# A change to a kernel

A Trainium2 kernel in Tile. Each change is traced through the code before it is run; then its result is given, and at the end why.

## The inputs

From the reference program:

~~~python
D_MODEL = 1024
BATCH = 1
SEQ = 256
DEPTH = 1
HEAD_DIM = 64
ROT_DIM = HEAD_DIM // 4
ROPE_THETA = 500000.0
QBLK = 128
DA_HEADS = 4
DA_V_DIM = 2 * HEAD_DIM
DA_QK_W = DA_HEADS * 2 * HEAD_DIM
DA_V_W = DA_HEADS * DA_V_DIM
DIL_PAIRS = ((128, 1), (512, 4), (2048, 16))
DIL_GROUPS = len(DIL_PAIRS)
DIL_HEADS = 8
DIL_W = DIL_HEADS * HEAD_DIM
IN_COLS = 2 * DA_QK_W + DA_V_W + 3 * DIL_GROUPS * DIL_W + 2 * D_MODEL
N_EXPERTS = 32
TOP_K = 4
D_FF = D_MODEL
SWIGLU_ALPHA = 1.702
SWIGLU_LIMIT = 7.0
MOE_BLK = 128
DN_ALPHA = (2 * DEPTH) ** 0.25
DN_BETA = (8 * DEPTH) ** -0.25
EPS = 1e-5
kernel_name = "hybrid_diffattn_dilated_moe_deepnorm"
_drawn_inputs = setup_inputs
def setup_inputs(seed: int = 0) -> dict:
    key = jax.random.key(seed)
    ks = jax.random.split(key, 24)
    f32 = jnp.float32
    L = DEPTH
    def nrm(k, shape, scale):
        return jax.random.normal(k, shape, f32) * scale
    return {
        "x": nrm(ks[0], (BATCH, SEQ, D_MODEL), 1.0),
        "w_in": nrm(ks[1], (L, D_MODEL, IN_COLS), D_MODEL ** -0.5),
        "b_gate": nrm(ks[2], (L, 2 * D_MODEL), 0.02),
        "lam_q1": nrm(ks[3], (L, HEAD_DIM), 0.1),
        "lam_k1": nrm(ks[4], (L, HEAD_DIM), 0.1),
        "lam_q2": nrm(ks[5], (L, HEAD_DIM), 0.1),
        "lam_k2": nrm(ks[6], (L, HEAD_DIM), 0.1),
        "subln_g": 1.0 + nrm(ks[7], (L, DA_V_DIM), 0.02),
        "w_oa": nrm(ks[8], (L, DA_V_W, D_MODEL), DA_V_W ** -0.5),
        "w_ob": nrm(ks[9], (L, DIL_W, D_MODEL), DIL_W ** -0.5),
        "w_o": nrm(ks[10], (L, D_MODEL, D_MODEL), DN_BETA * D_MODEL ** -0.5),
        "ln1_g": 1.0 + nrm(ks[11], (L, D_MODEL), 0.02),
        "ln1_b": nrm(ks[12], (L, D_MODEL), 0.02),
        "w_router": nrm(ks[13], (L, D_MODEL, N_EXPERTS), D_MODEL ** -0.5),
        "b_router": nrm(ks[14], (L, N_EXPERTS), 0.01),
        "w_gu": nrm(ks[15], (L, N_EXPERTS, D_MODEL, 2 * D_FF), D_MODEL ** -0.5),
        "b_gu": nrm(ks[16], (L, N_EXPERTS, 2 * D_FF), 0.02),
        "w_down": nrm(ks[17], (L, N_EXPERTS, D_FF, D_MODEL), DN_BETA * D_FF ** -0.5),
        "b_down": nrm(ks[18], (L, N_EXPERTS, D_MODEL), 0.02),
        "ln2_g": 1.0 + nrm(ks[19], (L, D_MODEL), 0.02),
        "ln2_b": nrm(ks[20], (L, D_MODEL), 0.02),
    }
def setup_inputs(seed=0):
    import zlib
    import numpy as np
    out = dict(_drawn_inputs(seed))
    spreads = {}
    factors = {'b_gate': 7.744,
     'lam_q1': 4.492,
     'lam_k1': 3.65,
     'lam_q2': 8.0,
     'subln_g': 5.358,
     'b_router': 4.492,
     'b_gu': 8.0,
     'b_down': 6.44,
     'ln2_g': 2.835,
     'ln2_b': 2.949}
    for name, (base, spread) in spreads.items():
        noise = np.random.default_rng([zlib.crc32(name.encode()), seed]).standard_normal(out[name].shape)
        drawn = base * np.exp(spread * noise) if base else spread * noise
        out[name] = __import__('jax').numpy.asarray(drawn.astype(out[name].dtype))
    for name, factor in factors.items():
        out[name] = (out[name] * factor).astype(out[name].dtype)
    return out
~~~

## The kernel

This version passes the check below. Parts that the changes do not touch are left out, as marked.

~~~python
from contextlib import ExitStack
import concourse.bass as bass
import concourse.tile as tile
from concourse import mybir
from concourse._compat import with_exitstack
F32 = mybir.dt.float32
F32R = mybir.dt.float32r
BF = mybir.dt.bfloat16
I32 = mybir.dt.int32
U32 = mybir.dt.uint32
AF = mybir.ActivationFunctionType
OP = mybir.AluOpType
AX = mybir.AxisListType
PSUM = bass.MemoryType.PSUM
T = 256
D = 1024
NE = 32
ALPHA = 2.0 ** 0.25
EPS = 1e-5
LAMBDA_INIT = 0.2
NEG = -1e30
TWO = {6: 2, 12: 3, 18: 4, 24: 5}
SCHED = [(0, 1), (1, 1)]
for _i in range(2, NE):
    SCHED.append((TWO[_i], 2) if _i in TWO else (_i + 4 - sum(p < _i for p in TWO), 1))
NST = 2
LATE = 20
AHEAD, PITCH = 3, 11
PARTS = (1, 4, 7, 8, 9, 11, 12)
FILLS = [(5, 6, 1), (7, 6, 1), (11, 7, 2), (12, 3, 2), (13, 2, 2), (13, 6, 1), (15, 3, 1), (18, 2, 2), (18, 5, 2)]
DIL = [(9, 5, "s00"), (9, 7, "s01"), (10, 0, "n00"), (10, 1, "s10"), (10, 2, "n01"), (10, 3, "s11"), (10, 4, "t0"),
       (10, 5, "n10", "u0"), (10, 6, "s20"), (10, 7, "n11"), (11, 0, "t1"), (11, 1, "u1", "s21"), (11, 2, "n20"),
       (11, 3, "s30"), (11, 4, "n21"), (11, 5, "s31"), (11, 6, "n30"), (11, 7, "n31"), (12, 2, "o0"), (12, 3, "t2"),
       (12, 4, "u2", "o1"), (12, 5, "t3"), (12, 6, "u3", "o2"), (12, 7, "o3")]
ORDER = [list(range(8)) + [8, 10, 9, 11], list(range(12))]
C_ID, C_IO = 0, 128
C_KEY, C_POS, C_CAP, C_IOE, C_FOLD = 256, 288, 320, 352, 384
C_KEYC, C_ECOL, C_NH = 416, 417, 418
NCONST = 419
C_TRI, C_CC, C_SS = 0, 128, 160
NFIRST = 192
@with_exitstack
def layer(ctx: ExitStack, tc: tile.TileContext, x_tok, x_t, wmix, b_gate, lam, subln, ln, lnc, w_r, b_r, *rest):
    nc = tc.nc
    EW, (b_down, consts, first, masks, out) = rest[:12], rest[12:]
    def bcast(ap):
        return bass.AP(tensor=ap.tensor, offset=ap.offset, ap=[[0, 128]] + [list(a) for a in ap.ap])
    cp = ctx.enter_context(tc.tile_pool(name="cp", bufs=1, side="left"))
    ringa = ctx.enter_context(tc.tile_pool(name="ringa", bufs=6, side="left"))
    xp = ctx.enter_context(tc.tile_pool(name="xp", bufs=1, side="right"))
    gp = ctx.enter_context(tc.tile_pool(name="gp", bufs=1, side="right"))
    xt = ringa.tile([128, 8, T], F32, tag="slot", name="xt")
    chunk0 = [ringa.tile([128, 2064], F32, tag="slot", name="w") for _ in range(2)]
    for k0, k1 in ((0, 1), (1, 2), (2, 4), (4, 6), (6, 8)):
        nc.sync.dma_start(xt[:, k0:k1], x_t[:, k0:k1])
        nc.sync.dma_start(chunk0[k0 // 4][:, k0 % 4 * 512:(k0 % 4 + k1 - k0) * 512], wmix[0, :, k0 * 512:k1 * 512])
    x1 = xp.tile([128, 2, D], F32)
    def wchunk(i):
        if i == 0:
            return chunk0
        w = [ringa.tile([128, 2064], F32, tag="slot", name="w") for _ in range(2)]
        for h in range(2):
            nc.sync.dma_start(w[h][:, 0:2048], wmix[i, :, h * 2048:h * 2048 + 2048])
        return w
    wch = {0: wchunk(0), 1: wchunk(1)}
    cst = cp.tile([128, NCONST], F32)
    nc.sync.dma_start(cst, consts)
    ident = cst[:, C_ID:C_ID + 128]
    mhalf = cst[:, C_NH:C_NH + 1]
    lrow = cp.tile([32, 128], F32)
    nc.sync.dma_start(lrow, ln)
    tri = cp.tile([128, 128], BF)
    ones = cp.tile([128, 128], BF)
    man = ctx.enter_context(tc.manual_schedule())
    nc.vector.memset(ones, 1.0)
    mix = ExitStack()
    att = ExitStack()
    mp = mix.enter_context(tc.tile_pool(name="mp", bufs=1, side="right"))
    ws = mix.enter_context(tc.tile_pool(name="ws", bufs=4, side="right"))
    att2 = ExitStack()
    early = ctx.enter_context(tc.tile_pool(name="ringe", bufs=2, side="left"))
    ap = att.enter_context(tc.tile_pool(name="ap", bufs=1, side="left"))
    sc = att2.enter_context(tc.tile_pool(name="sc", bufs=2, side="right"))
    ps1s = ExitStack()
    ps1 = ps1s.enter_context(tc.tile_pool(name="ps1", bufs=1, space=PSUM))
    cs1 = ap.tile([128, NFIRST], F32)
    nc.sync.dma_start(cs1, first)
    msk = ap.tile([128, 896], F32)
    nc.sync.dma_start(msk, masks)
    lamt = ap.tile([128, 4, 64], F32, name="lamt")
    slg = ap.tile([128, 128], F32, name="slg")
    nc.sync.dma_start(lamt.rearrange("p a d -> p (a d)"), bcast(lam))
    nc.sync.dma_start(slg, bcast(subln))
    def small(shape, name):
        return ws.tile(shape, F32, name=name, bufs=1)
    wr = small([128, 8, NE], "wr")
    brow = small([128, NE], "brow")
    csr = small([128, NE], "csr")
    wrg = small([128, 8, NE], "wrg")
    lg = small([128, 2, NE], "lg")
    lts = small([128, 128], "lts")
    eq = small([128, 2, 4, NE], "eq")
    bc = mp.tile([128, D], F32, tag="bc", name="bgate")
    def slots8(names, n):
        return [mp.tile([128, 2064], F32R, tag=f"a{i}", name=x)[:, 0:2048].rearrange("p (k t) -> p k t", k=n)
                for i, x in enumerate(names)]
    xh, xl = slots8(("xh", "xl"), 8)
    def split(h, l, src):
        nc.scalar.copy(h, src)
        nc.vector.tensor_tensor(l, src, h.bitcast(F32), op=OP.subtract)
    warm = ps1.tile([128, 128], F32, tag="s", name="warm", bufs=2)
    for i in range(31):
        nc.tensor.matmul(warm, ones, ones, start=i == 0, stop=i == 30)
    lsum = cp.tile([128, 4], F32)
    waiting = []
    def step(f):
        f()
        for d in waiting:
            d[0] -= 1
        due = [d for d in waiting if d[0] <= 0]
        waiting[:] = [d for d in waiting if d[0] > 0]
        for d in due:
            d[1]()
    def later(delay, f):
        waiting.append([delay, f])
    def drain():
        while waiting:
            waiting.pop(0)[1]()
    CH = [0, 1, 2, 3, 4, 6, 7, 9, 10, 5, 8, 11, 12, 16, 13, 14, 15, 17, 18, 19]
    SEQ = []
    for i in CH:
        SEQ += [(i, k, 0) for k in range(8)] if i < 16 else [(i, k, c) for c in range(2) for k in range(4)]
    parts, made = {}, [0]
    def fresh():
        h = ws.tile([128, 512], F32R, tag="wh", name="wh")
        l = ws.tile([128, 512], F32R, tag="wl", name="wl")
        return h, l
    def ahead(n):
        while made[0] < min(n, len(SEQ)):
            i, k, c = SEQ[made[0]]
            made[0] += 1
            if i == 0:
                split(xh[:, k], xl[:, k], xt[:, k])
            if (i, c) == (19, 0):
                if k % 2 == 0:
                    w3.append(gp.tile([128, 2, 2, 512], F32R, tag=f"g{2 + k // 2}", name="w3"))
                hl = w3[-1][:, k % 2, 0], w3[-1][:, k % 2, 1]
            else:
                hl = fresh()
            if i < 16:
                src = wch[i][k // 4][:, k % 4 * 512:k % 4 * 512 + 512]
            else:
                src = wch[i][c][:, k * 512:k * 512 + 512]
            split(*hl, src)
            parts[i, k, c] = hl
    w3 = []
    def tile_of(x, t):
        return x[..., t * 128:t * 128 + 128]
    def turn_of(x, t):
        return x[:, t:T:2]
    def classes(x):
        return x.rearrange("p (t c i) -> p c i t", t=2, c=4)
    def three(o, ah, al, hl, k, t, first, last, of=tile_of):
        h, l = of(ah[:, k], t), of(al[:, k], t)
        n = 0
        for o in o if isinstance(o, tuple) else (o,):
            cs = slice(n, n + o.shape[1])
            n = cs.stop
            nc.tensor.matmul(o, h, hl[0][:, cs], start=first, stop=False)
            nc.tensor.matmul(o, h, hl[1][:, cs], start=False, stop=False)
            nc.tensor.matmul(o, l, hl[0][:, cs], start=False, stop=last)
    def run(i, k, c, acc, ah, al, ka, first, last, of=tile_of):
        p = CH.index(i)
        s_ = SEQ.index((i, k, c)) % 8
        if s_ == (1 if p else 5) and p + 2 < len(CH):
            wch[CH[p + 2]] = wchunk(CH[p + 2])
        ahead(8 * p + s_ + 1 + AHEAD)
        def f():
            for t in range(2):
                three(acc[t], ah, al, parts[i, k, c], ka, t, first, last, of)
        step(f)
        for hook in hooks.get((p, s_), ()):
            hook()
    hooks = {}
    def at(p, s_, f):
        hooks.setdefault((p, s_), []).append(f)
    def proj(i, of=turn_of):
        acc = [ps1.tile([128, 512], F32, tag="acc", name="acc", bufs=4) for _ in range(2)]
        for k in range(8):
            run(i, k, 0, acc, xh, xl, k, k == 0, k == 7, of)
        return acc
    def proj_qk(i):
        acc = proj(i)
        stage[0] += 1
        q = qs[:, stage[0] % 2]
        for t in range(2):
            nc.scalar.copy(q[:, t], acc[t])
        qv = q.rearrange("p t (h e) -> p t h e", e=64)
        qT = ap.tile([128, 4, T], F32, tag="qkT", name="qT", bufs=6)
        def flip(t):
            p = ps1.tile([128, 4, 128], F32, tag="tp", name="tp", bufs=2)
            for c in range(4):
                nc.tensor.transpose(p[:, c], q[:, t, c * 128:c * 128 + 128], ident)
            nc.vector.tensor_copy(qT[:, :, t * 128:t * 128 + 128], p)
        for t in range(2):
            ra = ap.tile([128, 8, 16], F32, tag="ra", name="ra", bufs=2)
            rb = ap.tile([128, 8, 16], F32, tag="rb", name="rb", bufs=2)
            cc = cs1[:, C_CC + 16 * t:C_CC + 16 * t + 16][:, None, :].to_broadcast([128, 8, 16])
            s0 = cs1[:, C_SS + 16 * t:C_SS + 16 * t + 8][:, None, :].to_broadcast([128, 8, 8])
            s1 = cs1[:, C_SS + 16 * t + 8:C_SS + 16 * t + 16][:, None, :].to_broadcast([128, 8, 8])
            nc.gpsimd.tensor_tensor(ra, qv[:, t, :, 0:16], cc, op=OP.mult)
            nc.gpsimd.tensor_tensor(rb[:, :, 0:8], qv[:, t, :, 8:16], s0, op=OP.mult)
            nc.gpsimd.tensor_tensor(rb[:, :, 8:16], qv[:, t, :, 0:8], s1, op=OP.mult)
            nc.gpsimd.tensor_tensor(qv[:, t, :, 0:16], ra, rb, op=OP.add)
            later(3 + 2 * t, lambda t=t: flip(t))
        return qT
    def proj_v(i):
        acc = proj(i)
        v = vs[:, i > 2]
        for t in range(2):
            nc.scalar.copy(v[:, t], acc[t])
        return v
    def proj_vc(i, g):
        acc = proj(i, tile_of)
        for t in range(2):
            for u in range(2):
                def out(t=t, u=u):
                    nc.scalar.copy(vc[g * 64:g * 64 + 64, 2 * t + u], acc[t][u * 64:u * 64 + 64])
                later(1 + t, out) if t else out()
    def y_tile(i):
        return gp.tile([128, 2, 4, T], F32R, tag=f"g{i}", name=f"y{i}")
    ya, yb = y_tile(0), []
    qs = gp.tile([128, 2, 2, 512], F32, tag="g1", name="qs")
    vs = gp.tile([128, 2, 2, 512], F32, tag="g2", name="vs")
    stage = [0]
    vc = gp.tile([128, 4, 512], F32, tag="g3", name="vc")
    gates = []
    neglam = lsum[:, 3:4]
    def lambdas():
        scr = ap.tile([128, 64], F32, tag="ya", name="scr", bufs=2)
        for j in range(2):
            nc.vector.tensor_tensor_reduce(scr, lamt[:, 2 * j], lamt[:, 2 * j + 1], scale=1.0, scalar=0.0,
                                           op0=OP.mult, op1=OP.add, accum_out=lsum[:, j:j + 1])
        nc.scalar.activation(lsum[:, 0:2], lsum[:, 0:2], AF.Exp)
        nc.vector.tensor_scalar(lsum[:, 2:3], lsum[:, 0:1], lsum[:, 1:2], LAMBDA_INIT, op0=OP.subtract, op1=OP.add)
        nc.vector.tensor_scalar(neglam, lsum[:, 2:3], -1.0, None, op0=OP.mult)
        nc.vector.tensor_scalar(slg, slg, 1.0 - LAMBDA_INIT, None, op0=OP.mult)
        nc.vector.tensor_copy(tri, cs1[:, C_TRI:C_TRI + 128])
    def head(h):
        e = sc.tile([128, 2, 384], F32, tag="e", name="e", bufs=2)
        st = sc.tile([128, 16], F32, tag="st", name="st")
        of, MASK = (slice(0, 128), slice(128, 384)), (msk[:, 256:384], msk[:, 0:256])
        def scores(c):
            s = ps1.tile([128, 384], F32, tag="s", name="s", bufs=2)
            rs = slice(c * 64, c * 64 + 64)
            for t in range(2):
                nc.tensor.matmul(s[:, of[t]], tile_of(qa[rs, h], t), ka[rs, h, 0:128 + 128 * t], start=True, stop=True)
            for t in range(2):
                i = 2 * c + t
                nc.vector.tensor_tensor_reduce(e[:, c, of[t]], s[:, of[t]], MASK[t], scale=1.0, scalar=-3e38,
                                               op0=OP.add, op1=OP.max, accum_out=st[:, i:i + 1])
            nc.vector.tensor_scalar(st[:, 4 + 2 * c:6 + 2 * c], st[:, 2 * c:2 * c + 2], -0.125, None, op0=OP.mult)
            for t in range(2):
                i = 2 * c + t
                nc.scalar.activation(e[:, c, of[t]], e[:, c, of[t]], AF.Exp, bias=st[:, 4 + i:5 + i], scale=0.125,
                                     accum_out=st[:, 8 + i:9 + i])
        def difference():
            nc.vector.reciprocal(st[:, 12:16], st[:, 8:12])
            nc.vector.tensor_scalar(st[:, 14:16], st[:, 14:16], neglam, None, op0=OP.mult)
            for t in range(2):
                nc.vector.tensor_scalar(e[:, 1, of[t]], e[:, 1, of[t]], st[:, 14 + t:15 + t], None, op0=OP.mult)
                nc.vector.scalar_tensor_tensor(e[:, 0, of[t]], e[:, 0, of[t]], st[:, 12 + t:13 + t], e[:, 1, of[t]],
                                               op0=OP.mult, op1=OP.add)
        aT = sc.tile([128, 3, 128], F32, tag="pT", name="aT", bufs=2)
        yn = ap.tile([128, 2, 128], F32, tag="ya", name="yn", bufs=2)
        sq = sc.tile([128, 8], F32, tag="sq", name="sq")
        o = []
        def flip():
            p = ps1.tile([128, 3, 128], F32, tag="tp", name="tp", bufs=2)
            for k in range(3):
                nc.tensor.transpose(p[:, k], e[:, 0, k * 128:k * 128 + 128], ident)
            nc.scalar.copy(aT, p)
        def values():
            o.append(ps1.tile([128, 2, 128], F32, tag="s", name="o", bufs=2))
            for t in range(2):
                for k in range(1 + t):
                    nc.tensor.matmul(o[0][:, t], aT[:, t + k], va[:, k, h * 128:h * 128 + 128], start=k == 0, stop=k == t)
            for t in range(2):
                nc.scalar.activation(yn[:, t], o[0][:, t], AF.Square, accum_out=sq[:, t:t + 1])
        def norm():
            nc.vector.tensor_scalar(sq[:, 2:4], sq[:, 0:2], 1.0 / 128, EPS, op0=OP.mult, op1=OP.add)
            nc.gpsimd.tensor_tensor(sq[:, 4:6], sq[:, 2:4], mhalf.to_broadcast([128, 2]), op=OP.pow)
        def scaled():
            for t in range(2):
                nc.vector.scalar_tensor_tensor(yn[:, t], o[0][:, t], sq[:, 4 + t:5 + t], slg, op0=OP.mult, op1=OP.mult)
        def back():
            p = ps1.tile([128, 2, 128], F32, tag="tp", name="tp", bufs=2)
            for t in range(2):
                nc.tensor.transpose(p[:, t], yn[:, t], ident)
            split(ya[:, 0, h], ya[:, 1, h], p.rearrange("p a b -> p (a b)"))
        scores(0)
        for n, f in zip(PARTS, (lambda: scores(1), difference, flip, values, norm, scaled, back)):
            later(n, f)
    A = (ringa, "slot")
    G = [(gp, f"g{i}") for i in range(4)]
    SLOTS = ["e"] * 2 + ["b"] * 4 + ["c"] * 2 + [G[0], A, A, G[1], A, A, "d1", A, A, G[2], G[3], "d0", "d2"]
    NS = len(SLOTS)
    ITEMS = [(j, c) for j in range(NE) for c in ORDER[j >= LATE]]
    NORM = next(i for i in range(12 * (NE - 4), len(ITEMS)) if i % NS == SLOTS.index(G[0]))
    ITEMS.insert(NORM, "norm")
    chunks, src = {}, {}
    def slot(i, n):
        if i >= NORM + NS:
            i = NORM + 1 + (i - NORM - NS) % (NS - 1)
        s_ = SLOTS[i % NS]
        pool, tag = (rings[s_], "slot") if isinstance(s_, str) else s_
        return pool.tile([128, 2064], F32, tag=tag, name="w")[:, 0:n]
    def sources(j, idx):
        if j < NST:
            return [e[j] for e in EW]
        e = bass.ds(nc.sync.value_load(idx, min_val=0, max_val=NE - 1), 1)
        return [w[e].rearrange("o p f -> (o p) f") for w in EW]
    filled, rings, ring = [0], {"e": early}, ExitStack()
    def pool(name, bufs, side, st=ring):
        return st.enter_context(tc.tile_pool(name=name, bufs=bufs, side=side, reuse_waits="tile"))
    def scores_done():
        att.close()
        rings["b"] = pool("ringb", 4, "left")
    def fill():
# ... lines 330 to 337 left out
        if c == 0:
            src[j] = sources(j, order[0:1, j:j + 1] if j >= NST else None)
        n = 2048 if c else 2064
        w = slot(i, n)
        if j == NE - 1 and c > 9:
            for h in range(2):
                nc.sync.dma_start(w[:, h * 1024:h * 1024 + 1024].rearrange("p (k n) -> p k n", k=4),
                                  src[j][10 + h].rearrange("p (k n) -> p k n", k=4)[:, :, (c - 10) * 256:(c - 9) * 256])
        else:
            nc.sync.dma_start(w, src[j][c])
        chunks[j, c] = w
    at(11, 7, scores_done)
    for p, s_, n in FILLS:
        at(p, s_, lambda n=n: [fill() for _ in range(n)])
    qa = proj_qk(0)
    ka = proj_qk(1)
    at(2, 2, lambdas)
    va = proj_v(2)
    OFE = (slice(0, 256), slice(256, 640))
    def dilated_s(c, t):
        if t == 0:
            dil[c] = (sc.tile([128, 2, 640], F32, tag="e", name="ed", bufs=2),
                      sc.tile([128, 16], F32, tag="std", name="std", bufs=3))
        e, st = dil[c]
        n = 128 + 128 * t
        ss = [ps1.tile([128, n + 128], F32, tag="s", name="s", bufs=2) for _ in range(2)]
        for j in range(2):
            rs = slice(j * 64, j * 64 + 64)
            nc.tensor.matmul(ss[j][:, 0:n], tile_of(qg[0][rs, c], t), kg[0][rs, c, 0:n], start=True, stop=True)
            for g in range(2):
                for q in range(4):
                    nc.tensor.matmul(ss[j][32 * q:32 * q + 32, n + 64 * g:n + 64 * g + 64],
                                     qg[1 + g][rs, c, t * 128 + 32 * q:t * 128 + 32 * q + 32],
                                     classes(kg[1 + g][rs, c])[:, q], start=True, stop=True)
        for j in range(2):
            i = 2 * t + j
            x = e[:, j, OFE[t]]
            nc.vector.tensor_tensor_reduce(x, ss[j], msk[:, 256 + OFE[t].start:256 + OFE[t].stop], scale=1.0, scalar=-3e38,
                                           op0=OP.add, op1=OP.max, accum_out=st[:, i:i + 1])
            nc.vector.tensor_scalar(st[:, 4 + i:5 + i], st[:, i:i + 1], -0.125, None, op0=OP.mult)
            nc.scalar.activation(x, x, AF.Exp, bias=st[:, 4 + i:5 + i], scale=0.125, accum_out=st[:, 8 + i:9 + i])
    def dilated_n(c, t):
        e, st = dil[c]
        nc.vector.reciprocal(st[:, 12 + 2 * t:14 + 2 * t], st[:, 8 + 2 * t:10 + 2 * t])
        for j in range(2):
            nc.vector.tensor_scalar(e[:, j, OFE[t]], e[:, j, OFE[t]], st[:, 12 + 2 * t + j:13 + 2 * t + j], None,
                                    op0=OP.mult)
    def flips(c, js, ks):
        p = ps1.tile([128, len(js), len(ks), 128], F32, tag="tp", name="tp", bufs=2)
        for i, j in enumerate(js):
            for u, k in enumerate(ks):
                nc.tensor.transpose(p[:, i, u], dil[c][0][:, j, k * 128:k * 128 + 128], ident)
        to = dil[c, "T"][:, js[0]:js[-1] + 1, ks[0]:ks[-1] + 1]
        if js == (1,):
            nc.vector.tensor_copy(to, p)
        else:
            nc.scalar.copy(to, p)
    def dilated_t(c):
        dil[c, "T"] = sc.tile([128, 2, 5, 128], F32, tag="pT", name="eT", bufs=2)
        flips(c, (0, 1), (0, 1))
        flips(c, (0,), (2, 3, 4))
    def dilated_u(c):
        flips(c, (1,), (2, 3, 4))
    def dilated_o(c):
        eT = dil[c, "T"]
        if not c:
            yb.append(y_tile(1))
        o = ps1.tile([128, 2, 128], F32, tag="s", name="o", bufs=2)
        cs = [slice(c * 128 + j * 64, c * 128 + j * 64 + 64) for j in range(2)]
        for q in range(4):
            for j in range(2):
                nc.tensor.matmul(o[j * 64:j * 64 + 64, :, 32 * q:32 * q + 32], vc[:, q, cs[j]],
                                 eT[:, j, 1:5:3, 32 * q:32 * q + 32], start=q == 0, stop=False, skip_group_check=True)
        for t, k, m in ((0, 0, 0), (1, 0, 2), (1, 1, 3)):
            for j in range(2):
                nc.tensor.matmul(o[j * 64:j * 64 + 64, t], vg[:, k, cs[j]], eT[:, j, m], start=False, stop=m == 3,
                                 skip_group_check=True)
        split(yb[0][:, 0, c], yb[0][:, 1, c], o.rearrange("p a b -> p (a b)"))
    dilated = {"s": dilated_s, "n": dilated_n, "t": dilated_t, "u": dilated_u, "o": dilated_o}
    lncol = cp.tile([128, 2, 8], F32, name="lncol")
    def inputs():
        nc.sync.dma_start(bc, bcast(b_gate[0:D]))
        nc.sync.dma_start(x1, x_tok)
        nc.sync.dma_start(wr, w_r)
        nc.sync.dma_start(lncol, lnc)
        nc.sync.dma_start(brow, bcast(b_r))
    def router_sums():
        nc.gpsimd.tensor_tensor(wrg, wr, lncol[:, 0][:, :, None].to_broadcast([128, 8, NE]), op=OP.mult)
        p = ps1.tile([2, NE], F32, tag="s", name="gb", bufs=2)
        for k in range(8):
            nc.tensor.matmul(p, lncol[:, :, k], wr[:, k], start=k == 0, stop=k == 7)
        gb = small([2, NE], "gb")
        nc.vector.tensor_copy(gb, p)
        def rows():
            p = ps1.tile([128, 2, NE], F32, tag="s", name="bw", bufs=2)
            for i in range(2):
                nc.tensor.matmul(p[:, i], ident[0:2, i:i + 1].to_broadcast([2, 128]), gb, start=True, stop=True)
            nc.vector.tensor_scalar(csr, p[:, 0], -1.0, None, op0=OP.mult)
            nc.vector.tensor_tensor(brow, brow, p[:, 1], op=OP.add)
        later(2, rows)
    qg, kg, dil = [], [], {}
    for h in range(4):
        later(1 + PITCH * h, lambda h=h: head(h))
    at(6, 2, inputs)
    at(8, 2, router_sums)
    for p, s_, *what in DIL:
        at(p, s_, lambda what=what: [dilated[w[0]](*[int(a) for a in w[1:]]) for w in what])
    for g in range(3):
        qg.append(proj_qk(3 + 3 * g))
        kg.append(proj_qk(4 + 3 * g))
    vg = proj_v(5)
    proj_vc(8, 0)
    def proj_gate(g, bc):
        acc = proj(12 + g)
        if not g:
            gates.extend(gp.tile([128, 4, 512], F32, tag=f"g{i + 2}", name=f"gates{i}") for i in range(2))
        for t in range(2):
            to = acc[t] if g == 1 else gates[t][:, g]
            nc.vector.tensor_tensor(to, acc[t], bc[:, (g % 2) * 512:(g % 2) * 512 + 512], op=OP.add)
            nc.scalar.activation(to, to, AF.Tanh, scale=0.5)
        if g == 1:
            for t in range(2):
                y = gates[t][:, 1]
                nc.vector.scalar_tensor_tensor(y, acc[t], 1.0, y, op0=OP.add, op1=OP.mult)
    def accs():
        a = [[ps1.tile([128, 512], F32, tag="acc", name="acc", bufs=4) for _ in range(2)] for _ in range(2)]
        return [[a[c][t] for c in range(2)] for t in range(2)]
    m = [x.rearrange("p (u k) t -> p u k t", u=2) for x in slots8(("m0", "m1"), 8)]
    def gated(b, c, acc):
        for t in range(2):
            g = gates[t][:, 2 * b + c]
            nc.vector.scalar_tensor_tensor(g, g, 1.0, acc[t][c], op0=OP.add, op1=OP.mult)
        def flip(t):
            p = ps1.tile([128, 4, 128], F32, tag="tp", name="tp", bufs=2)
            for k in range(4):
                nc.tensor.transpose(p[:, k], gates[t][:, 2 + c, k * 128:k * 128 + 128], ident)
            ts = slice(t * 128, t * 128 + 128)
            h = m[c][:, 0, :, ts]
            nc.scalar.activation(h, p, AF.Copy, scale=0.5)
            nc.vector.scalar_tensor_tensor(m[c][:, 1, :, ts], p, 0.5, h.bitcast(F32), op0=OP.mult, op1=OP.subtract)
        if b:
            for t in range(2):
                g = gates[t][:, 2 + c]
                nc.vector.tensor_tensor(g, g, gates[t][:, c], op=OP.add)
                later(2 + t, lambda t=t: flip(t))
    def gated_product(b, yy):
        acc = accs()
        for c in range(2):
            for k in range(4):
                run(16 + b, k, c, [acc[t][c] for t in range(2)], yy[:, 0], yy[:, 1], k, k == 0, k == 3)
            if (b, c) != (0, 1):
                gated(b, c, acc)
            else:
                nc.scalar.copy(gates[0][:, 1], acc[0][1])
                nc.vector.tensor_copy(gates[1][:, 1], acc[1][1])
    proj_vc(11, 1)
    proj_gate(0, bc)
    att2.close()
    rings["c"] = pool("ringc", 2, "left")
    wk0 = pool("wk0", 1, "left")
    bc2 = wk0.tile([128, D], F32, tag="xg0", name="bgate")
    nc.sync.dma_start(bc2, bcast(b_gate[D:]))
    gated_product(0, ya)
    proj_gate(1, bc)
    proj_gate(2, bc2)
    proj_gate(3, bc2)
    gated_product(1, yb[0])
    acc = accs()
    acc[1][1] = acc[1][1][:, 0:256], ps1.tile([128, 256], F32, tag="s", name="acc", bufs=2)
    for c in range(2):
        for k in range(4):
            run(18, k, c, [acc[t][c] for t in range(2)], m[0][:, 0], m[0][:, 1], k, k == 0, False)
    top = cp.tile([128, 2, 8], F32)
    tix = cp.tile([128, 2, 8], U32)
    mkb = cp.tile([128, 2, NE], BF)
    io32 = cst[:, C_IOE:C_IOE + NE]
    rg = cp.tile([128, 4, NE], F32)
    zT0 = mp.tile([128, 2, 4, 128], F32, tag="bc", name="zT0")
    oh0 = wk0.tile([128, 2, 64 * NST], F32, tag="oh", name="oh0")
    mvs = [(cp.tile([128, 2 + t, 6], F32, name=f"bns{t}"),
            cp.tile([128, 5], F32, tag="mv", name="mv", bufs=2)) for t in range(2)]
    def normed(t, c0, c1, o):
        zs = x1[:, t, c0:c1]
        nc.vector.scalar_tensor_tensor(zs, zs, ALPHA, o, op0=OP.mult, op1=OP.add)
        nc.vector.bn_stats(mvs[t][0][:, (c0 + 256) // 512 if c0 < 768 else 2], x1[:, t, c0:c1])
    def norm_end(stt, mv):
        nc.vector.bn_aggr(mv[:, 0:2], stt)
        nc.vector.tensor_scalar(mv[:, 2:3], mv[:, 1:2], EPS, None, op0=OP.add)
        nc.gpsimd.tensor_tensor(mv[:, 3:4], mv[:, 2:3], mhalf, op=OP.pow)
    def norm_shift(mv):
        nc.vector.scalar_tensor_tensor(mv[:, 4:5], mv[:, 0:1], -1.0, mv[:, 3:4], op0=OP.mult, op1=OP.mult)
    def norm_rows(t):
        mv = mvs[t][1]
        for c in range(2):
            z = x1[:, t, c * 512:c * 512 + 512]
            nc.scalar.activation(z, z, AF.Identity, bias=mv[:, 4:5], scale=mv[:, 3:4])
    def flip_rows(t, k0, n, zT):
        p = ps1.tile([128, n, 128], F32, tag="tp", name="tp", bufs=2)
        for k in range(n):
            nc.tensor.transpose(p[:, k], x1[:, t, (k0 + k) * 128:(k0 + k) * 128 + 128], ident)
        nc.scalar.copy(zT, p)
        return zT
    lp = ps1.tile([128, 4, NE], F32, tag="s", name="lp", bufs=2)
    def into(i, l, r, start=False):
        nc.tensor.matmul(lp[:, i], l, r, start=start, stop=True, skip_group_check=True)
    def logits(lt, zT, k0):
        for k in range(zT.shape[1]):
            o = lt[32 * k:32 * k + 32, :]
            nc.tensor.matmul(o, wrg[:, k0 + k], zT[:, k], start=k0 == 0, stop=k0 > 0, skip_group_check=True)
    def logits_end(t, zT=None, k0=8):
        into(t, lts, cst[:, C_FOLD:C_FOLD + NE], t == 0)
        for k in range(k0, 8):
            into(t, zT[:, k], wrg[:, k])
    def top4(t):
        mv = mvs[t][1]
        nc.vector.scalar_tensor_tensor(lg[:, t], csr, mv[:, 0:1], lp[:, t], op0=OP.mult, op1=OP.add)
        nc.vector.scalar_tensor_tensor(lg[:, t], lg[:, t], mv[:, 3:4], brow, op0=OP.mult, op1=OP.add)
        nc.vector.max(top[:, t], lg[:, t])
        nc.vector.max_index(tix[:, t], top[:, t], lg[:, t])
        nc.vector.tensor_tensor(eq[:, t], io32[:, None, :].to_broadcast([128, 4, NE]),
                                tix[:, t, 0:4][:, :, None].to_broadcast([128, 4, NE]), op=OP.is_equal)
        with nc.allow_low_precision("zeros and ones"):
            nc.vector.tensor_reduce(mkb[:, t], eq[:, t].rearrange("p j e -> p e j"), axis=AX.X, op=OP.add)
    def ranks(t):
        if t:
            into(3, ones, mkb[:, 0])
        into(2 + t, tri, mkb[:, t])
    def places(t):
        nc.vector.scalar_tensor_tensor(rg[:, t], lp[:, 2 + t], 1.0, mkb[:, t], op0=OP.add, op1=OP.mult)
        nc.vector.tensor_tensor(oh0[:, t].rearrange("p (j i) -> p j i", j=NST),
                                cst[:, C_IO:C_IO + 64][:, None, :].to_broadcast([128, NST, 64]),
                                rg[:, t, 0:NST][:, :, None].to_broadcast([128, NST, 64]), op=OP.is_equal)
    def first_rows(t, ks):
        for k in ks:
            nc.tensor.matmul(xg0p[k % 4][:, k // 4], x1[:, t, k * 128:k * 128 + 128], oh0[:, t],
                             start=t == 0 and k < 4, stop=t == 1, skip_group_check=True)
    def first_out(k):
        g, b = lncol[:, 0, k:k + 1], lncol[:, 1, k:k + 1]
        if k % 2:
            nc.scalar.activation(xg0[:, k], xg0p[k % 4][:, k // 4], AF.Identity, bias=b, scale=g)
        else:
            nc.vector.tensor_scalar(xg0[:, k], xg0p[k % 4][:, k // 4], g, b, op0=OP.mult, op1=OP.add)
    assert not waiting
    ahead(len(SEQ))
    def w_o(t, c, ks, h=None):
        for k in ks:
            hl = parts[19, k, c]
            o = acc[t][c]
            if h is not None:
                o, hl = o[h], [x[:, h * 256:h * 256 + 256] for x in hl]
            three(o, m[1][:, 0], m[1][:, 1], hl, k, t, False, k == 3)
    zT1 = wk0.tile([128, 8, 128], F32, tag="xg0", name="zT1")
# ... lines 590 to 599 left out
    lt = ps1.tile([128, 128], F32, tag="acc", name="lt", bufs=4)
# ... lines 601 to 603 left out
    logits(lt, zT0[:, 1], 4)
    nc.scalar.copy(lts, lt)
    w_o(1, 1, range(2), 0)
    logits_end(0)
# ... lines 608 to 612 left out
    lt = ps1.tile([128, 128], F32, tag="acc", name="lt", bufs=4)
# ... lines 614 to 620 left out
    logits(lt, zT1[:, 4:6], 4)
    nc.scalar.copy(lts, lt)
    normed(1, 768, 1024, acc[1][1][1])
    norm_end(*mvs[1])
    flip_rows(1, 6, 2, zT1[:, 6:8])
    xg0p = [ps1.tile([128, 2, 128], F32, tag="acc", name="xgp0", bufs=4) for _ in range(4)]
# ... lines 627 to 634 left out
    xg0 = wk0.tile([128, 8, 64 * NST], F32, tag="xg0", name="xg0")
# ... lines 636 to 638 left out
    def second_rows(k):
        first_rows(1, [k])
        first_out(k)
# ... lines 642 to 646 left out
    def spread(which, i):
        p = ps1.tile([128, 512], F32, tag="tp", name="lnp", bufs=2)
        for q in range(4):
            r = 16 * which + 4 * i + q
            nc.tensor.matmul(p[:, q * 128:q * 128 + 128], ident[0:32, r:r + 1].to_broadcast([32, 128]), lrow,
                             start=True, stop=True)
        return p
    def norm_spread():
        w = chunks["norm"]
        for i in range(4):
            later(3 + 3 * i, lambda i=i: nc.scalar.copy(w[:, i * 512:i * 512 + 512], spread(1, i)))
    def onehot(rank, oh):
        for t in range(2):
            nc.vector.tensor_scalar(oh[:, t], cst[:, C_IO:C_IO + 64], rank[t], None, op0=OP.is_equal)
    def weighted(rank, gate):
        og = wk.tile([128, 2, 128], F32, tag="og", name="og")
        for t in range(2):
            nc.vector.tensor_scalar(og[:, t], cst[:, C_IO:C_IO + 128], rank[t], gate[t], op0=OP.is_equal, op1=OP.mult)
        ogT = wk.tile([128, 2, 128], F32, tag="ogT", name="ogT", bufs=2)
        def flip():
            p = ps1.tile([128, 2, 128], F32, tag="tp", name="ogp", bufs=2)
            for t in range(2):
                nc.tensor.transpose(p[:, t], og[:, t], ident)
            nc.scalar.copy(ogT, p)
        later(2, flip)
        return ogT
    xgs = [(wk0, "xg0"), (wk, "xg")]
    def gather(oh, n):
        xgs.append(xgs.pop(0))
        xg = xgs[-1][0].tile([128, 8, 128], F32, tag=xgs[-1][1], name="xg")
        def half(k):
            p = ps1.tile([128, 4, 128], F32, tag="tp", name="xgp", bufs=2)
            for i in range(4):
                for t in range(2):
                    nc.tensor.matmul(p[:, i, 0:n], x1[:, t, (k + i) * 128:(k + i) * 128 + 128], oh[:, t, 0:n],
                                     start=t == 0, stop=t == 1)
            nc.vector.tensor_copy(xg[:, k:k + 4, 0:n], p[:, :, 0:n])
        later(1, lambda: half(0))
        later(2, lambda: half(4))
        return xg
    def bias_of(w):
        bias = cp.tile([128, 16], F32, tag="bgu", name="bgu", bufs=3)
        nc.gpsimd.tensor_copy(bias, w[:, 2048:2064])
        return bias
    def expert_in(ws_, xg, b, n, done, between=None):
        g = ps1.tile([128, 512], F32, tag="s", name="gu", bufs=2)
        def pair(k):
            for u in range(2):
                o = k % 2 * 1024 + u * 512
                nc.tensor.matmul(g[u * 64:u * 64 + 64, :], xg[:, k, b * 64:b * 64 + 64], ws_(4 * n + k // 2)[:, o:o + 512],
                                 start=k == 0, stop=k == 7)
        for k in range(8):
            step(lambda: pair(k))
            if done and k % 2:
                done()
            if between and 0 < k < 5:
                between(k + 3)
        return g
    def expert_in_end(bias, g, n, act, delay):
        bias = bias[:, 8 * n:8 * n + 8].rearrange("p (c u) -> p c u", u=2)
        gt = wk.tile([128, 512], F32, tag="gt", name="gt", bufs=2)
        nc.scalar.copy(gt, g)
        def flip():
            p = ps1.tile([128, 4, 2, 64], F32, tag="tp", name="gup", bufs=2)
            for c in range(4):
                nc.tensor.transpose(p[:, c].rearrange("p u s -> p (u s)"), gt[:, c * 128:c * 128 + 128], ident)
            h = wk.tile([128, 4, 2, 64], F32, tag="h", name="h")
            a = act[:, 4 * n:4 * n + 4]
            nc.vector.tensor_tensor(h, p, bias[:, :, :, None].to_broadcast([128, 4, 2, 64]), op=OP.add)
            nc.vector.tensor_scalar(h[:, :, 0], h[:, :, 0], 7.0, None, op0=OP.min)
            nc.scalar.activation(a, h[:, :, 0], AF.Sigmoid, scale=1.702)
            nc.vector.tensor_scalar(h[:, :, 1], h[:, :, 1], 7.0, -7.0, op0=OP.min, op1=OP.max)
            nc.vector.tensor_tensor(a, a, h[:, :, 0], op=OP.mult)
            nc.vector.scalar_tensor_tensor(a, h[:, :, 1], 1.0, a, op0=OP.add, op1=OP.mult)
        if delay:
            later(delay, flip)
        else:
            flip()
    def back(d, ogT, n, cs, ended=None, delay=2):
        dn = wk.tile([128, 512], F32, tag="gt", name="ds_", bufs=2)
        nc.scalar.copy(dn[:, cs], d[:, cs])
        def add():
            for t in range(2):
                add_to_y(ogT[:, t], dn[:, cs], t, n, cs)
                if ended:
                    ended(t, n, cs)
        later(delay, add)
    def expert_out(ws_, act, ogT, done, late, last=False):
        d = [None, None]
        def pair(c, k):
            n = c // 2 - 4
            for u in range(2):
                o = (k % 4 + u) * 512
                nc.tensor.matmul(d[n][u * 64:u * 64 + 64, :], act[:, k + u], ws_(c)[:, o:o + 512],
                                 start=k == 0, stop=k == 6)
        def quarter(c, k, cs):
            for u in range(2):
                o = (k + u) * 256
                nc.tensor.matmul(d[1][u * 64:u * 64 + 64, cs], act[:, k + u], ws_(c)[:, o:o + 256],
                                 start=k == 0, stop=k == 6, skip_group_check=True)
        for c in ORDER[late][8:]:
            n, h = divmod(c - 8, 2)
            if h == 0 or last and n:
                d[n] = ps1.tile([128, 512], F32, tag="s", name="dn", bufs=2)
            if last and n:
                cs = slice(h * 256, h * 256 + 256)
                for k in range(0, 8, 2):
                    step(lambda: quarter(c, k, cs))
                back(d[n], ogT, n, cs, last_norm, 4 - 2 * h)
                continue
            for k in (4 * h, 4 * h + 2):
                step(lambda: pair(c, k))
            if done:
                done()
            if h:
                back(d[n], ogT, n, slice(0, 512), last_norm if last else None)
    y = [[ps1.tile([128, 512], F32, tag="acc", name="y", bufs=4) for _ in range(2)] for _ in range(2)]
    touched = set()
    def add_to_y(lhs, rhs, t, n, cs=slice(0, 512)):
        nc.tensor.matmul(y[t][n][:, cs], lhs, rhs, start=(t, n) not in touched, stop=False, skip_group_check=True)
        touched.add((t, n))
    def cols(a, k, j):
        return [a[:, k + t, j:j + 1] for t in range(2)]
    def rank(j, b):
        if b == 0:
            return cols(rgs, 0, j)
        r = cp.tile([128, 2], F32, tag="rk", name="rk", bufs=4)
        nc.vector.tensor_scalar(r, rgs[:, 0:2, j], 64.0 * b, None, op0=OP.subtract)
        return [r[:, t:t + 1] for t in range(2)]
    key = cp.tile([128, NE], F32)
    col = cp.tile([NE, 4], F32)
    cmp = cp.tile([NE, NE], F32)
    perm = cp.tile([NE, NE], F32)
    oc = cp.tile([128, 2, NE], F32)
    order = cp.tile([128, NE], I32)
    gw = cp.tile([128, 2, 4], F32)
    gs = cp.tile([128, 8], F32)
    rgT = cp.tile([NE, 4, 128], F32)
    rgs = cp.tile([128, 4, NE], F32)
    cap = cst[:, C_CAP:C_CAP + NE]
    cums = cp.tile([128, 2, 1 + NE], F32)
    cum = cums[:, 1]
    nov = cp.tile([128, 1], I32)
    cnt = cp.tile([128, 1], F32)
    def sort_a():
        p = ps1.tile([128, 2, NE], F32, tag="tp", name="cn", bufs=2)
        nc.tensor.matmul(p[:, 0], ones, mkb[:, 0], start=True, stop=False)
        nc.tensor.matmul(p[:, 0], ones, mkb[:, 1], start=False, stop=True)
        nc.tensor.matmul(p[0:NE, 1, 0:1], mkb[:, 0], ones[:, 0:1], start=True, stop=False)
        nc.tensor.matmul(p[0:NE, 1, 0:1], mkb[:, 1], ones[:, 0:1], start=False, stop=True)
        nc.vector.scalar_tensor_tensor(key, p[:, 0], 32.0, cst[:, C_KEY:C_KEY + NE], op0=OP.mult, op1=OP.add)
        nc.vector.tensor_copy(col[:, 3:4], p[0:NE, 1, 0:1])
        nc.vector.tensor_scalar(col[:, 0:1], col[:, 3:4], 32.0, cst[0:NE, C_KEYC:C_KEYC + 1], op0=OP.mult, op1=OP.add)
        nc.vector.tensor_scalar(cmp, key[0:NE], col[:, 0:1], None, op0=OP.is_gt)
        nc.vector.tensor_reduce(col[:, 1:2], cmp, axis=AX.X, op=OP.add)
        nc.vector.tensor_scalar(perm, cst[0:NE, C_POS:C_POS + NE], col[:, 1:2], None, op0=OP.is_equal)
    def sort_b():
        p = ps1.tile([128, 2, NE], F32, tag="tp", name="po", bufs=2)
        nc.tensor.matmul(p[:, 0], cst[0:NE, C_ECOL:C_ECOL + 1].to_broadcast([NE, 128]), perm, start=True, stop=True)
        nc.tensor.matmul(p[:, 1], col[:, 3:4].to_broadcast([NE, 128]), perm, start=True, stop=True)
        nc.vector.tensor_copy(oc, p)
        nc.vector.tensor_copy(order, oc[:, 0])
    def gates_of_four():
        nc.vector.tensor_scalar(gs[:, 0:2], top[:, :, 0], -1.0, None, op0=OP.mult)
        for t in range(2):
            nc.scalar.activation(gw[:, t], top[:, t, 0:4], AF.Exp, bias=gs[:, t:t + 1], accum_out=gs[:, 2 + t:3 + t])
        nc.vector.reciprocal(gs[:, 4:6], gs[:, 2:4])
        for t in range(2):
            nc.vector.tensor_scalar(gw[:, t], gw[:, t], gs[:, 4 + t:5 + t], None, op0=OP.mult)
            nc.vector.tensor_tensor(eq[:, t], eq[:, t], gw[:, t][:, :, None].to_broadcast([128, 4, NE]), op=OP.mult)
            nc.vector.tensor_reduce(rg[:, 2 + t], eq[:, t].rearrange("p j e -> p e j"), axis=AX.X, op=OP.add)
    def sort_c():
        p = ps1.tile([NE, 4, 128], F32, tag="tp", name="prt", bufs=2)
        for j in range(4):
            nc.tensor.transpose(p[:, j], rg[:, j], ident)
        nc.vector.tensor_copy(rgT, p)
    def sort_d():
        p = ps1.tile([128, 4, NE], F32, tag="tp", name="prs", bufs=2)
        for j in range(4):
            nc.tensor.matmul(p[:, j], rgT[:, j], perm, start=True, stop=True)
        nc.vector.tensor_copy(rgs, p)
    def scale_rows():
        def part(c, i):
            p = spread(0, 2 * i + c)
            for t in range(2):
                z = x1[:, t, c * 512:c * 512 + 512]
                nc.vector.tensor_tensor(z, z, p, op=(OP.mult, OP.add)[i])
        for c in range(2):
            for i in range(2):
                later(9 + 4 * c + 2 * i, lambda c=c, i=i: part(c, i))
    def overflow():
        ov = wk.tile([128, 4, NE], F32, tag="h", name="ov")
# ... lines 839 to 852 left out
    while filled[0] < NS:
        fill()
    later(3, sort_a)
    later(1, gates_of_four)
    later(6, sort_b)
    later(7, sort_c)
    later(8, sort_d)
    scale_rows()
    later(8, overflow)
    blocks = [(j, b) for j, (_, nb) in enumerate(SCHED) for b in range(nb)]
    place = {(j, 0): (xg0, j) for j in range(NST)}
    def prepare(j):
        for b in range(SCHED[j][1]):
            if (j, b) not in place:
                i = blocks.index((j, b))
                two = blocks[i:i + 2]
                oh = wk0.tile([128, 2, 128], F32, tag="oh", name="oh")
                for i, jb in enumerate(two):
                    onehot(rank(*jb), oh[:, :, i * 64:i * 64 + 64])
                xg = gather(oh, 64 * len(two))
                for i, jb in enumerate(two):
                    place[jb] = (xg, i)
    def residual():
        aid = wk0.tile([128, 128], F32, tag="oh", name="aid")
        nc.vector.tensor_scalar(aid, ident, ALPHA, None, op0=OP.mult)
        for t in range(2):
            for n in range(2):
                later(2 + 2 * t + n, lambda t=t, n=n: (add_to_y(rgT[:, 2 + t], bdn[:, n * 512:n * 512 + 512], t, n),
                                           add_to_y(aid, x1[:, t, n * 512:n * 512 + 512], t, n)))
    stt = [cp.tile([128, 3, 6], F32, tag="bns2", name="bns2", bufs=2) for _ in range(2)]
    mv = [cp.tile([128, 5], F32, tag="mv", name="mv", bufs=2) for _ in range(2)]
    def last_norm(t, n, cs):
        i = n + cs.start // 256
        nc.vector.bn_stats(stt[t][:, i], y[t][n][:, cs])
        if i == 2:
            norm_end(stt[t], mv[t])
            if t == 0:
                nc.gpsimd.tensor_scalar(mv[0][:, 4:5], mv[0][:, 0:1], mv[0][:, 3:4], -1.0, op0=OP.mult, op1=OP.mult)
    for j, (_, nb) in enumerate(SCHED):
        late = j >= LATE
        def of_j(c):
            return chunks[j, c]
        acts = [wk.tile([128, 8, 64], F32, tag="act", name="act", bufs=2) for _ in range(nb)]
# ... lines 896 to 899 left out
        for n in range(2):
            for b in range(nb):
                done = fill if b == nb - 1 else None
                g = expert_in(of_j, *place[j, b], n, done, second_rows if j + n == 0 else None)
                expert_in_end(bias, g, n, acts[b], 0 if j == NE - 1 else 1 if late else 2)
                if n == 0:
                    ogTs.append(weighted(rank(j, b), cols(rgs, 2, j)))
            if n == 0 and j == 0:
                bdn = wk.tile([NE, D], F32, tag="xg", name="bdn")
                nc.sync.dma_start(bdn, b_down)
            if n == 0 and j == 1:
                residual()
            if n == 1 and j + 1 < NE:
                prepare(j + 1)
        for b in range(nb):
            expert_out(of_j, acts[b], ogTs[b], fill if b == nb - 1 else None, late, j == NE - 1)
    drain()
    lnt = chunks["norm"]
    n_over = nc.values_load(nov[0:1, 0:1], min_val=0, max_val=48)
    with tc.If(n_over > 0):
        with tc.For_i(0, n_over, 1):
            sel = wk.tile([128, 3, NE], F32, tag="og", name="sel")
            val = cp.tile([128, 8], F32, tag="val", name="val")
            ei = cp.tile([128, 1], I32, tag="ei", name="ei")
# ... lines 924 to 936 left out
            for c in range(12):
                n = 2048 if c else 2064
                w12.append(slot(9 + c, n))
                nc.sync.dma_start(w12[c], sr[c])
            oh = wk0.tile([128, 2, 128], F32, tag="oh", name="oh")
# ... lines 942 to 946 left out
            act = wk.tile([128, 8, 64], F32, tag="act", name="act", bufs=2)
# ... lines 948 to 956 left out
    def out_piece(t, c0, c1):
        nc.sync.dma_start(out[t, :, c0:c1], x1[:, t, c0:c1])
# ... lines 959 to 984 left out
    def half(w):
        return w.reshape(4, 128, 2, 512).transpose(1, 2, 0, 3).reshape(1, 128, 4096)
# ... lines 987 to 1040 left out
_ARGS = ["x_tok", "x_t", "wmix", "b_gate", "lam", "subln", "ln", "lnc", "w_r", "b_r"] + [
    f"wg{c}" for c in range(8)] + [f"wd{c}" for c in range(4)] + ["b_down", "consts", "first", "masks"]
def kernel(**inputs):
# ... lines 1044 to 1049 left out
    for name in _ARGS:
        a = np.ascontiguousarray(laid[name])
        arrays[f"in_{name}_dram"] = a
        args.append(nc.dram_tensor(f"in_{name}_dram", a.shape, mybir.dt.from_np(a.dtype), kind="ExternalInput").ap())
    args.append(nc.dram_tensor("out_0_dram", (2, 128, D), F32, kind="ExternalOutput").ap())
# ... lines 1055 to 1062 left out
~~~

## The check

Each version is built for the chip and then run in the instruction-level simulator with its race detector on. The run must end, and the outputs must be finite and agree with the reference within bounds. A version can fail by a data race, a semaphore race, a deadlock, NaN or inf, wrong values, a read of memory that it has not written, or a refusal by the build. The simulator fills memory that was never written with NaN and refuses most reads of bytes that still belong to an earlier tile. Tile gives a tile its slot at its first write; tiles of one tag take their slots in the order in which the code first writes them, while other ready work may be reordered; a deadlock over slots is found when the kernel is built. The race detector takes semaphore waits and drains, with what follows from them, as order. Queue order serves between TensorE's matmuls and transposes, except in the row-tile case below; on another engine it does not order a compute instruction's write after an earlier compute instruction's read, whatever the distance. It also counts as data races, when nothing orders them, two engines on one PSUM bank and 32-partition quadrant, reads included; two matmuls from different row tiles of one tiling mode into one bank and quadrant; and two Pool instructions in which different Q7 cores both read or both write the same 16 partitions, the cores being counted from each operand's start partition. A wait on an engine's compute instruction covers its earlier compute instructions. Most reads of SBUF or PSUM bytes last written under another tensor's name are refused, padding included.

## Change 1, to the kernel above

~~~diff
--- before.py
+++ after.py
@@ -25,13 +25,11 @@
     SCHED.append((TWO[_i], 2) if _i in TWO else (_i + 4 - sum(p < _i for p in TWO), 1))
 NST = 2
 LATE = 20
-AHEAD, PITCH = 3, 11
-PARTS = (1, 4, 7, 8, 9, 11, 12)
+AHEAD, PITCH = 3, 12
+PARTS = (2, 5, 8, 9, 10, 12, 13)
 FILLS = [(5, 6, 1), (7, 6, 1), (11, 7, 2), (12, 3, 2), (13, 2, 2), (13, 6, 1), (15, 3, 1), (18, 2, 2), (18, 5, 2)]
-DIL = [(9, 5, "s00"), (9, 7, "s01"), (10, 0, "n00"), (10, 1, "s10"), (10, 2, "n01"), (10, 3, "s11"), (10, 4, "t0"),
-       (10, 5, "n10", "u0"), (10, 6, "s20"), (10, 7, "n11"), (11, 0, "t1"), (11, 1, "u1", "s21"), (11, 2, "n20"),
-       (11, 3, "s30"), (11, 4, "n21"), (11, 5, "s31"), (11, 6, "n30"), (11, 7, "n31"), (12, 2, "o0"), (12, 3, "t2"),
-       (12, 4, "u2", "o1"), (12, 5, "t3"), (12, 6, "u3", "o2"), (12, 7, "o3")]
+DIL = """77 s00; 79 n00 s01; 81 n01; 82 s10; 83 t0; 84 n10 u0 s11; 86 n11 s20; 88 t1 n20 s21; 89 u1; 90 n21 s30;
+    92 n30 s31; 94 n31; 98 o0; 99 t2; 100 u2 o1; 101 t3; 102 u3 o2; 103 o3"""
 ORDER = [list(range(8)) + [8, 10, 9, 11], list(range(12))]
 C_ID, C_IO = 0, 128
 C_KEY, C_POS, C_CAP, C_IOE, C_FOLD = 256, 288, 320, 352, 384
@@ -226,7 +224,7 @@
             for u in range(2):
                 def out(t=t, u=u):
                     nc.scalar.copy(vc[g * 64:g * 64 + 64, 2 * t + u], acc[t][u * 64:u * 64 + 64])
-                later(1 + t, out) if t else out()
+                later(4 * t + 2 * u, out) if t + u else out()
     def y_tile(i):
         return gp.tile([128, 2, 4, T], F32R, tag=f"g{i}", name=f"y{i}")
     ya, yb = y_tile(0), []
@@ -440,8 +438,9 @@
         later(1 + PITCH * h, lambda h=h: head(h))
     at(6, 2, inputs)
     at(8, 2, router_sums)
-    for p, s_, *what in DIL:
-        at(p, s_, lambda what=what: [dilated[w[0]](*[int(a) for a in w[1:]]) for w in what])
+    for one in DIL.split(";"):
+        i, *what = one.split()
+        at(int(i) // 8, int(i) % 8, lambda what=what: [dilated[w[0]](*[int(a) for a in w[1:]]) for w in what])
     for g in range(3):
         qg.append(proj_qk(3 + 3 * g))
         kg.append(proj_qk(4 + 3 * g))
~~~

### Trace

1. The diff, hunk by hunk.
 - Constants: `PITCH` 11 to 12 and `PARTS` to `(2, 5, 8, 9, 10, 12, 13)`. These move the pieces of `head`: SBUF tags "e", "st", "pT", "ya", "sq" and PSUM tags "s" and "tp".
 - `DIL` becomes a string of flat step numbers. It moves pieces `s`, `n`, `t`, `u`: tags "e", "std", "pT", "s", "tp".
 - `proj_vc`: `later(4 * t + 2 * u, out) if t + u else out()`. It moves the copies from PSUM tag "acc" into `vc` (tag "g3").
 - The registering loop parses the string and uses `int(i) // 8, int(i) % 8`.

2. The clock. Each `run` calls `step(f)` and then the hooks of `(p, s_)`, with flat index N = 8p + s_. A `later(d, ..)` made after step N fires inside step N + d, ahead of that step's hooks. The heads are registered after `proj_v(2)`, that is after step 23, so `later(1 + PITCH * h, ..)` fires at 24, 36, 48 and 60.

3. Heads. The offsets put `scores(1)` at +2, `difference` +5, `flip` +8, `values` +9, `norm` +10, `scaled` +12, `back` +13. Does the next head take the PSUM slot of `o` too early? Tag "s" has 2 slots. At step 36, `head(1)` stands earlier in `waiting` than `scaled` of head 0, so its first score tile follows o_0 and takes the slot of head 0's second score tile. That tile was read by step 26. The next score tile, at 38, takes o_0's slot, and o_0 is last read in `scaled` at 36. No cycle arises.

4. The last head: 60, `scores(1)` 62, `difference` 65, `flip` 68, `values` 69, `scaled` 72, `back` 73. Are `qa` and `ka` still needed when "qkT" (6 slots) wraps? The seventh qT is `proj_qk(9)` at p = 7, which ends at step 63 and first writes at 66. The last read of `qa` and `ka` is at 62. Closed. `router_sums` takes "s" tiles at 66 and 68; each is read by an instruction issued beside it, and o_3 at 69 follows in turn.

5. The string. `split(";")` gives 18 pieces and `one.split()` removes the newline. `77` gives (9, 5), `98` gives (12, 2) and `103` gives (12, 7). All keys exist, and `w[0]`, `w[1:]` still work for "o0" and "s00". Every old entry is present: eight s, eight n, four t, four u, four o.

6. Order inside the dilated pieces.
 - c = 0: s00 77, n00 79, s01 79, n01 81, t0 83, u0 84.
 - c = 1: s10 82, n10 and s11 84, n11 86, t1 88, u1 89.
 - c = 2: s20 86, n20 and s21 88, n21 90, t2 99, u2 100.
 - c = 3: s30 90, n30 and s31 92, n31 94, t3 101, u3 102.
 Every `n` follows its `s`, and every transpose follows both `n`.

7. Slots of those pieces. "e" has 2: s20 at 86 takes ed0, last read by u0 at 84; s30 at 90 takes ed1, last read by u1 at 89. s00 at 77 takes e_2 and s10 at 82 takes e_3, which `flip` read at 68. "std" has 3: c = 3 takes c = 0's, last read by n01 at 81. "pT" has 2: eT0 at 83 and eT1 at 88 follow aT_3, read at 69; eT2 at 99 follows o0 at 98; eT3 at 101 follows o1 at 100. `scores_done` closes `ap` at 95, after s31 at 92, the last reader of `msk`, `qg` and `kg`. All closed.

8. `vc` for g = 0. `CH` puts chunk 8 at p = 10, so `proj_vc(8, 0)` ends after step 87. The copies `vc[0:64, 2 * t + u]` come: index 0 at once, index 1 at 89, index 2 at 91, index 3 at 93. The PSUM tiles of p = 10 are needed again at p = 12, step 96. 93 is before 96, so that is closed.

9. `vc` for g = 1. Chunk 11 is p = 11, so `proj_vc(11, 1)` ends after step 95. Delays are 4t + 2u:
 - (0, 0): at once, `vc[64:128, 0]`.
 - (0, 1): delay 2, step 97, `vc[64:128, 1]`.
 - (1, 0): delay 4, step 99, `vc[64:128, 2]`.
 - (1, 1): delay 6, step 101, `vc[64:128, 3]`.
 Under the old line `later(1 + t, out) if t else out()`, both t = 1 copies fell at step 97.

10. When is `vc` first read? `dilated_o(0)` is the hook of 98, (12, 2): `vc[:, q, cs[j]]` for q in 0..3, all 128 partitions as the stationary operand. At 98 the copies of steps 99 and 101 have not been issued in code. So `vc[64:128, 2]` and `vc[64:128, 3]` have no earlier write. Tile orders accesses from the order in which they are traced, so the matmul precedes those copies as a read before a write. No wait can bring them forward.

11. Could those bytes hold something valid? `vc = gp.tile([128, 4, 512], F32, tag="g3", name="vc")` is the first tile of "g3" in a one-slot tag, in a pool opened at the start. The other users of "g3", `gates1` and `w3`, come later (`gates1` after step 103, `w3` as chunk 19 is split). The only writer of `vc` is `out`, and partitions 64 to 127 are written only by g = 1. Hence on every schedule q = 2 and q = 3 read bytes never written, which the simulator holds as NaN. `dilated_o(1)` at 100 repeats it for q = 3; o2 at 102 is after 101 and sound.

12. Remaining places. The p = 11 PSUM tiles are read until 101 and are next claimed by `accs()` at step 104, so no deadlock. `gates1` first writes "g3" after 103, behind o3. `assert not waiting` comes after step 151, far past 101. `out` on ScalarE keeps its operand kinds, so no operand rule changes.

13. Weighing. The head and dilated moves hold. The certain fault is in `proj_vc`: the two copies at 99 and 101 fall behind `dilated_o(0)` at 98, which reads half of `vc[:, 2]` and `vc[:, 3]` before anything wrote it. The same fault would also carry NaN into `yb`, but the read comes first. It is not a data race, since Tile orders the later copies after the read. The forecast is a refused read of unwritten memory.

Verdict before the run: it reads memory that it has not written, or goes out of bounds (chance of passing: 3 in 100).

### Result

The version read memory that it had not written, or went out of bounds.

~~~text
RuntimeError: Attempt to read data for sbuf tensor vc_166 (id: 34) accessed memory that's partially uninitialized
~~~

## Trying a fix

Steps 9 to 11 already found it: `vc_166` is `vc`, and "partially uninitialized" fits its partitions 64 to 127 at q = 2 and 3, whose copies the new delays 4 and 6 put at 99 and 101, behind the reading hook of 98.

~~~diff
--- before.py
+++ after.py
@@ -225,5 +225,5 @@
                 def out(t=t, u=u):
                     nc.scalar.copy(vc[g * 64:g * 64 + 64, 2 * t + u], acc[t][u * 64:u * 64 + 64])
-                later(4 * t + 2 * u, out) if t + u else out()
+                later(2 * t + u, out) if t + u else out()
     def y_tile(i):
         return gp.tile([128, 2, 4, T], F32R, tag=f"g{i}", name=f"y{i}")
~~~

The delays become 1, 2 and 3, so the last three copies for g = 1 fire at 96, 97 and 98. The last fires inside `step(f)`, before the hooks of 98, so `dilated_o(0)` is traced after every write of `vc`. For g = 0 they fall at 88 to 90. Both sets release their PSUM tiles earlier than before. The remaining risk is a fault hidden in the moved head or dilated pieces; a recount of their slots finds none. Chance of passing: 93 in 100.

The patched version passed the check.

The run confirms that with delays 1, 2 and 3 the build and the check pass; it was not run on a chip. The patch cures the fault: each copy into `vc` is now traced before `dilated_o(0)`. It gives up half of the copies' spacing, one step apart instead of two. The last copy shares step 98 with its reader, so another step of delay would bring the fault back. The run did not test the moved head and dilated pieces alone. The code shows no other place to mend.

## Why change 1 failed

Tile derives dependencies from accesses in traced order, so a matmul waits for copies traced before it and not for later ones. In the kernel before the change, `later(1 + t, out) if t else out()` put the t = 1 copies at step 97, ahead of `(12, 2, "o0")`.

A chip would be harmed: for partitions 64 to 127 at q = 2 and 3 the code gives the matmul no producer to wait for, so it multiplies whatever those SBUF bytes hold.

The trace in hindsight. The cause was right, and steps 9 to 11 decided it. Step 11 is incomplete where it gives `gates1` and `w3` as the other users of "g3": `G[3]` in `SLOTS` also sends expert weights there. It is the 19th entry and `FILLS` asks for only four fills by step 98, so these too come later and the conclusion stands. The heads and dilated moves keep their places in the patched version, which passed.

To carry over. When a change delays writes through a step counter and their readers are scheduled by hand, compute the step of every delayed write and of the first read of each slice, because Tile orders a read only after writes traced before it.
